# A change to a kernel

A Trainium2 kernel in Tile. Each change is traced through the code before it is run; then its result is given, and at the end why.

## The inputs

From the reference program:

~~~python
D_MODEL = 1024
BATCH = 1
SEQ = 2048
DEPTH = 1
CTX_LEN = 256
GRID_W = 64
N_MIXERS = 4
BRANCH_W = D_MODEL // 2
MIX_W = N_MIXERS * BRANCH_W
HEAD_DIM = 64
N_HEADS_A = BRANCH_W // HEAD_DIM
A_CONV = 4
RG_C = 8.0
B_CONV = 3
C_CONV = 31
POOL_WINDOWS = (2, 4, 8, 16)
POOL_GROUP = BRANCH_W // len(POOL_WINDOWS)
N_IN_SLOTS = 11
IN_W = N_IN_SLOTS * BRANCH_W
RMS_EPS = 1e-6
LN_EPS = 1e-5
kernel_name = "hybrid_parallel_group_flow_backbone"
_drawn_inputs = setup_inputs
def setup_inputs(seed: int = 0) -> dict:
    key = jax.random.key(seed)
    ks = jax.random.split(key, 26)
    f32 = jnp.float32
    nrm = lambda k, shape, s: jax.random.normal(k, shape, f32) * s
    u = jax.random.uniform(ks[12], (DEPTH, 2, BRANCH_W), f32, minval=0.9, maxval=0.999)
    pa = u ** (1.0 / RG_C)
    a_lam = jnp.log(pa) - jnp.log1p(-pa)
    return {
        "x": nrm(ks[0], (BATCH, SEQ, D_MODEL), 1.0),
        "c": nrm(ks[1], (BATCH, D_MODEL), 1.0),
        "ctx": nrm(ks[2], (BATCH, CTX_LEN, D_MODEL), 1.0),
        "c_ctx": nrm(ks[3], (D_MODEL,), 1.0),
        "mod_w": nrm(ks[4], (DEPTH, D_MODEL, 3 * D_MODEL), 0.5 * D_MODEL ** -0.5),
        "mod_b": nrm(ks[5], (DEPTH, 3 * D_MODEL), 0.02),
        "norm_g": 1.0 + nrm(ks[6], (DEPTH, D_MODEL), 0.05),
        "w_in": nrm(ks[7], (DEPTH, D_MODEL, IN_W), D_MODEL ** -0.5),
        "w_out": nrm(ks[8], (DEPTH, MIX_W, D_MODEL), MIX_W ** -0.5),
        "a_conv": nrm(ks[9], (DEPTH, 2, A_CONV, BRANCH_W), A_CONV ** -0.5),
        "a_wr": nrm(ks[10], (DEPTH, 2, N_HEADS_A, HEAD_DIM, HEAD_DIM), HEAD_DIM ** -0.5),
        "a_br": nrm(ks[11], (DEPTH, 2, BRANCH_W), 0.1),
        "a_wi": nrm(ks[13], (DEPTH, 2, N_HEADS_A, HEAD_DIM, HEAD_DIM), HEAD_DIM ** -0.5),
        "a_bi": nrm(ks[14], (DEPTH, 2, BRANCH_W), 0.1),
        "a_lam": a_lam,
        "b_conv": nrm(ks[15], (DEPTH, B_CONV, BRANCH_W), B_CONV ** -0.5),
        "c_conv": nrm(ks[16], (DEPTH, C_CONV, BRANCH_W), C_CONV ** -0.5),
        "c_ln_g": 1.0 + nrm(ks[17], (DEPTH, BRANCH_W), 0.05),
        "c_ln_b": nrm(ks[18], (DEPTH, BRANCH_W), 0.02),
        "c_pw": nrm(ks[19], (DEPTH, BRANCH_W, BRANCH_W), BRANCH_W ** -0.5),
        "c_pw_b": nrm(ks[20], (DEPTH, BRANCH_W), 0.02),
        "d_w": nrm(ks[21], (DEPTH, len(POOL_WINDOWS), POOL_GROUP, POOL_GROUP), POOL_GROUP ** -0.5),
        "d_b": nrm(ks[22], (DEPTH, len(POOL_WINDOWS), POOL_GROUP), 0.02),
        "d_scale": 1.0 + nrm(ks[23], (DEPTH, BRANCH_W), 0.1),
        "final_g": 1.0 + nrm(ks[24], (D_MODEL,), 0.05),
    }
def setup_inputs(seed=0):
    import zlib
    import numpy as np
    out = dict(_drawn_inputs(seed))
    spreads = {}
    factors = {'ctx': 200.0,
     'a_br': 8.0,
     'a_bi': 5.6,
     'c_ln_g': 22.802,
     'c_ln_b': 55.519,
     'c_pw_b': 41.663,
     'd_b': 8.0,
     'd_scale': 6.321,
     'c_ctx': 2.73}
    for name, (base, spread) in spreads.items():
        noise = np.random.default_rng([zlib.crc32(name.encode()), seed]).standard_normal(out[name].shape)
        drawn = base * np.exp(spread * noise) if base else spread * noise
        out[name] = __import__('jax').numpy.asarray(drawn.astype(out[name].dtype))
    for name, factor in factors.items():
        out[name] = (out[name] * factor).astype(out[name].dtype)
    return out
~~~

## The kernel

This version passes the check below.

~~~python
from contextlib import ExitStack
import concourse.bass as bass
import concourse.tile as tile
from concourse import mybir
from concourse.masks import make_identity
from concourse._compat import with_exitstack
F32 = mybir.dt.float32
F32R = mybir.dt.float32r
AF = mybir.ActivationFunctionType
ALU = mybir.AluOpType
MUL, ADD, SUB = ALU.mult, ALU.add, ALU.subtract
P = 128
T = 2048
D = 1024
TC = 256
W = 512
NK = D // P
NQ = W // P
NB = T // 512
GW = 64
GR = T // GW
WINS = (2, 4, 8, 16)
RG_C = 8.0
RMS_EPS = 1e-6
LN_EPS = 1e-5
R_C, R_CK, R_MODB, R_NG, R_ACONV, R_BR, R_BI, R_LAM, R_BCONV, R_CCONV = 0, 2, 4, 10, 12, 20, 22, 24, 26, 29
R_LNG, R_LNB, R_PWB, R_DB, R_DSC, R_ALL = 60, 61, 62, 63, 64, 65
R_EARLY = 12
URGENT = 1000000
JOBS = (
    "X0 Y0 c0 G6 B0 G1 G5 A0 D1 b0 G3 G0 C1 B1 A1 G7 G2 C2 c1 c2 G4 A2 C3 b1 B2 D0 D2 c3 A3 d0 D3 B3 a0 "
    "F2 d1 F0 a1 b2 F3 F1 a2 b3 d2"
)
VA, ZA, BB, BC, BV, ZB, CA, CG, ZC, DV, ZD = range(11)
@with_exitstack
def flow_backbone_kernel(
    ctx: ExitStack, tc: tile.TileContext, x, c, ctx_in, c_ctx, mod_w, mod_b, norm_g, w_in, w_out,
    a_conv, a_wr, a_br, a_wi, a_bi, a_lam, b_conv, c_conv, c_ln_g, c_ln_b, c_pw, c_pw_b,
    d_w, d_b, d_scale, final_g, out,
):
    nc = tc.nc
    PSUM = bass.MemoryType.PSUM
    const = ctx.enter_context(tc.tile_pool(name="const", bufs=1))
    big = ctx.enter_context(tc.tile_pool(name="big", bufs=4))
    mid = ctx.enter_context(tc.tile_pool(name="mid", bufs=3))
    wst_p = ctx.enter_context(tc.tile_pool(name="wst", bufs=2))
    wp = ctx.enter_context(tc.tile_pool(name="wp", bufs=3))
    lru_p = ctx.enter_context(tc.tile_pool(name="lru", bufs=4))
    acc_p = ctx.enter_context(tc.tile_pool(name="acc", bufs=1))
    zp = ctx.enter_context(tc.tile_pool(name="zp", bufs=3))
    bp = ctx.enter_context(tc.tile_pool(name="bp", bufs=2))
    sm = ctx.enter_context(tc.tile_pool(name="sm", bufs=2))
    dram = ctx.enter_context(tc.tile_pool(name="dram", bufs=1, space=bass.MemoryType.DRAM))
    pm = ctx.enter_context(tc.tile_pool(name="pm", bufs=4, space=PSUM))
    pg = ctx.enter_context(tc.tile_pool(name="pg", bufs=2, space=PSUM))
    aux = {}
    def aux_banks(kind):
        if aux:
            aux["scope"].close()
        aux["scope"] = ExitStack()
        pool = tc.tile_pool(name=f"pa{len(aux)}{kind}", bufs=2 if kind == "P" else 1, space=PSUM)
        aux["pool"] = aux["scope"].enter_context(pool)
    ctx.callback(lambda: aux["scope"].close())
    aux_banks("P")
    def l4(name, dt=F32, shape=(P, 1024)):
        return lru_p.tile(list(shape), dt, tag="l4", name=name)
    def z2(name, shape=(P, 512)):
        return zp.tile(list(shape), F32, tag="z2", name=name)
    def b2(name):
        return bp.tile([P, 512], F32, tag="b2", name=name)
    def mid_t(name, shape, dt=F32):
        return mid.tile(list(shape), dt, tag="mid", name=name)
    def main_ps(name):
        return pm.tile([P, 512], F32, tag="pm", name=name)
    def aux_ps(name):
        return aux["pool"].tile([P, 512], F32, tag="pa", name=name)
    def gate_ps(name):
        return pg.tile([P, 512], F32, tag="pg", name=name)
    def follow(later, earlier, reason):
        dep = mybir.DependencyInfo(mybir.DependencyClass.NoSync, mybir.DependencyReason.DATA)
        tc.add_manual_dep(later.ins, earlier.ins.name, dep, reason=reason)
    def split(hi, lo, src, sub=None):
        nc.scalar.activation(hi, src, AF.Copy)
        (sub or nc.vector).tensor_tensor(lo, src, hi.bitcast(F32), op=SUB)
    rows1 = z2("rows1", shape=(R_EARLY, W))
    for eng, r, n, src in (
        (nc.scalar, R_C, 2, c.rearrange("b (h w) -> (b h) w", w=W)),
        (nc.scalar, R_CK, 2, c_ctx.rearrange("(h w) -> h w", w=W)),
        (nc.gpsimd, R_MODB, 6, mod_b.rearrange("l (h w) -> (l h) w", w=W)),
        (nc.gpsimd, R_NG, 2, norm_g.rearrange("l (h w) -> (l h) w", w=W)),
    ):
        with tc.high_priority(offset=3 * URGENT):
            eng.dma_start(rows1[r : r + n, :], src)
    modw_t = [big.tile([P, NK, D], F32, tag="big", name=f"modw{part}") for part in range(2)]
    def load_modw(kk):
        for part in (1, 0):
            e = part * D + 256 * kk
            nc.sync.dma_start(
                modw_t[part][:, :, 256 * kk : 256 * kk + 256],
                mod_w[0, :, e : e + 256].rearrange("(k p) e -> p k e", p=P),
            )
    xs = [[l4(f"xt{i}") for i in range(4)]]
    def load_x(b):
        for i in range(4):
            nc.sync.dma_start(xs[b][i], x[0, (4 * b + i) * P : (4 * b + i + 1) * P, :])
    with tc.high_priority(offset=2 * URGENT):
        load_modw(0)
        load_x(0)
        for kk in range(1, 4):
            load_modw(kk)
    ident = const.tile([P, P], F32, name="ident")
    with tc.high_priority(offset=3 * URGENT):
        make_identity(nc, ident)
    onesm = const.tile([P, P], F32R, name="onesm")
    nc.scalar.activation(onesm, ident, AF.Copy, bias=1.0 / W, scale=0.0)
    fixed = const.tile([P, 4], F32, name="fixed")
    ones2, eps_rms, eps_ln = fixed[:, 0:2], fixed[:, 2:3], fixed[:, 3:4]
    for t, v in ((ones2, 1.0), (eps_rms, RMS_EPS), (eps_ln, LN_EPS)):
        nc.vector.memset(t, v)
    lacks = const.tile([P, sum(w // 2 for w in WINS)], F32, name="lacks")
    lack = []
    for w in WINS:
        at = sum(v // 2 for v in WINS if v < w)
        lack.append(lacks[:, at : at + w // 2])
        for i in range(w // 2):
            nc.gpsimd.memset(lacks[:, at + i : at + i + 1], w / (w // 2 + i))
    pt = const.tile([P, NQ, R_ALL], F32, name="pt")
    def par(r, q):
        return pt[:, q, r : r + 1]
    def transpose_rows(rows, r0, n):
        ps = aux_ps("pps")
        for q in range(NQ):
            nc.tensor.transpose(ps[:, q * P : q * P + n], rows[:, q * P : (q + 1) * P], ident[:n, :n])
        nc.vector.tensor_copy(pt[:, :, r0 : r0 + n], ps.rearrange("p (q n) -> p q n", n=P)[:, :, :n])
    with tc.high_priority(offset=3 * URGENT):
        transpose_rows(rows1, 0, R_EARLY)
    sc = const.tile([P, NK, 2], F32, name="sc")
    schl = const.tile([P, NK, 4], F32R, name="schl")
    pick = const.tile([4, 2], F32, name="pick")
    nc.vector.tensor_tensor(pick, ident[:4, 0:2], ident[:4, 2:4], op=ADD)
    modw_hl = big.tile([P, 2, 2, NK, 256], F32R, tag="big", name="modwhl")
    gk = const.tile([P, NK], F32, name="gk")
    mb = const.tile([P, 24], F32, name="mb")
    with tc.high_priority(offset=3 * URGENT):
        for w in range(2):
            r = R_C + 2 * w
            nc.scalar.activation(sc[:, :, w].rearrange("p (h q) -> p q h", q=NQ), pt[:, :, r : r + 2], AF.Silu)
        split(schl[:, :, 0:2], schl[:, :, 2:4], sc)
    nc.vector.tensor_copy(gk.rearrange("p (h q) -> p q h", q=NQ), pt[:, :, R_NG : R_NG + 2])
    nc.vector.tensor_copy(mb.rearrange("p (h q) -> p q h", q=NQ), pt[:, :, R_MODB : R_MODB + 6])
    mod = const.tile([P, 3, NK, 2], F32, name="mod")
    smul = const.tile([P, NK, 2], F32, name="smul")
    def mod_products(which, w, acc):
        nc.vector.tensor_scalar(acc, w(0), sc[:, 0, which : which + 1], None, op0=MUL)
        for k in range(1, NK):
            nc.vector.scalar_tensor_tensor(acc, w(k), sc[:, k, which : which + 1], acc, op0=MUL, op1=ADD)
    def mod_sums(part, e0, n, which, acc):
        ps = gate_ps("modps")
        for e in range(n):
            nc.tensor.matmul(ps[:, 2 * e : 2 * e + 2], lhsT=acc[:, e * P : (e + 1) * P], rhs=ones2, start=True, stop=True)
        m = part * NK + e0
        nc.vector.tensor_tensor(mod[:, part, e0 : e0 + n, which], ps[:, : 2 * n : 2], mb[:, m : m + n], op=ADD)
    def mod_scale(s, which):
        return nc.vector.scalar_tensor_tensor(smul[:, s, which], mod[:, 1, s, which], 1.0, gk[:, s], op0=ADD, op1=MUL)
    mod_end = [None]
    def modulation_pair(kk):
        cols = slice(256 * kk, 256 * kk + 256)
        ps = aux_ps("modps")[:4, :]
        for part in (1, 0):
            for h in range(2):
                ks = slice(4 * h, 4 * h + 4)
                hi, lo = (modw_hl[:, part, i, ks] for i in range(2))
                split(hi, lo, modw_t[part][:, ks, cols])
                for n, t in enumerate((hi, lo)):
                    for k in range(4):
                        nc.tensor.matmul(
                            ps[:, 256 * part : 256 * part + 256], lhsT=schl[:, 4 * h + k, :], rhs=t[:, k, :],
                            start=(h == 0 and n == 0 and k == 0), stop=(h == 1 and n == 1 and k == 3),
                        )
        row = b2("modrow")[:4, :]
        nc.vector.tensor_copy(row, ps)
        pt2 = aux_ps("modpt")
        for e in range(4):
            nc.tensor.matmul(pt2[:, 2 * e : 2 * e + 2], lhsT=row[:, e * P : (e + 1) * P], rhs=pick, start=True, stop=True)
        e0 = 2 * kk
        for part in (1, 0):
            nc.vector.tensor_tensor(
                mod[:, part, e0 : e0 + 2], pt2[:, 4 * part : 4 * part + 4].rearrange("p (k w) -> p k w", w=2),
                mb[:, part * NK + e0 : part * NK + e0 + 2].unsqueeze(2).broadcast_to([P, 2, 2]), op=ADD,
            )
        for w in range(2):
            mod_end[0] = mod_scale(slice(2 * kk, 2 * kk + 2), w)
    def mod_tile(part, e, which, acc, ws):
        n = NK // len(ws)
        for i, t in enumerate(ws):
            r, col = i * n * P, part * D + e * P
            nc.sync.dma_start(t, mod_w[0, r : r + n * P, col : col + P].rearrange("(k p) e -> p k e", p=P))
        mod_products(which, lambda k: ws[k // n][:, k % n, :], acc)
    def prepare(xs, which, dst, junk, first=None):
        n = len(xs)
        ss = sm.tile([P, 2, 4], F32, tag="ss", name="ss")
        rs = sm.tile([P, 4], F32, tag="rs", name="rs")
        for i in range(n):
            for u in range(2):
                half = xs[i][:, 512 * u : 512 * (u + 1)]
                if first is None and u == 1:
                    nc.vector.scalar_tensor_tensor(junk(i, u), half, 1.0, half, op0=MUL, op1=MUL, accum_out=ss[:, u, i : i + 1])
                else:
                    nc.scalar.activation(junk(i, u), half, AF.Square, accum_out=ss[:, u, i : i + 1])
        ss = ss[:, 0, :], ss[:, 1, :]
        nc.vector.tensor_tensor(ss[0][:, :n], ss[0][:, :n], ss[1][:, :n], op=ADD)
        ss = ss[0]
        nc.scalar.activation(rs[:, :n], ss[:, :n], AF.Sqrt, bias=eps_rms, scale=1.0 / D)
        nc.vector.reciprocal(rs[:, :n], rs[:, :n])
        for i in range(n):
            scaled = nc.vector.tensor_scalar(xs[i], xs[i], rs[:, i : i + 1], None, op0=MUL)
            if first is None:
                follow(scaled, mod_end[0], "the modulation goes first")
        m = n * P
        for kk in range(NK // 2):
            if first is not None:
                with tc.high_priority(offset=URGENT):
                    first(kk)
            hi, lo = dst(kk)
            for u in range(2):
                k = 2 * kk + u
                hf = z2("hf")[:, :m]
                ps = gate_ps("xps") if u == 1 or first is not None else aux_ps("xps")
                src = ps[:, :m]
                for i in range(n):
                    nc.tensor.transpose(ps[:, i * P : (i + 1) * P], xs[i][:, k * P : (k + 1) * P], ident)
                if u == 0 and first is None:
                    nc.vector.tensor_scalar(
                        hf, src, smul[:, k, which : which + 1], mod[:, 0, k, which : which + 1], op0=MUL, op1=ADD
                    )
                else:
                    nc.scalar.activation(
                        hf, src, AF.Identity, bias=mod[:, 0, k, which : which + 1], scale=smul[:, k, which : which + 1]
                    )
                split(hi[:, u], lo[:, u], hf)
    hb = []
    def prepare_block(b, xs, first=None):
        t = big.tile([P, NK, 2, 512], F32R, tag="big", name=f"hb{b}")
        prepare(
            xs, 0, lambda kk: (t[:, 2 * kk : 2 * kk + 2, 0, :], t[:, 2 * kk : 2 * kk + 2, 1, :]),
            lambda i, u: t[:, 2 * i + u, u, :] if b > 0 else gate_ps("xsq"), first,
        )
        hb.append(t)
    def load_w(slot, q, spare=False, sub=None):
        col = slot * W + q * P
        res = []
        with tc.high_priority(offset=URGENT):
            for hf in range(2):
                ws = wst_p.tile([P, 4, P], F32, tag="wst", name="ws")
                r = hf * 512
                nc.sync.dma_start(ws, w_in[0, r : r + 512, col : col + P].rearrange("(k p) e -> p k e", p=P))
                if spare and hf == 1:
                    both = acc_p.tile([P, 2, 4, P], F32R, tag="acc", name="whl")
                    wh, wl = both[:, 0], both[:, 1]
                else:
                    wh = wp.tile([P, 4, P], F32R, tag="wh", name="wh")
                    wl = wp.tile([P, 4, P], F32R, tag="wl", name="wl")
                split(wh, wl, ws, sub)
                res.append((wh, wl))
        return res
    def passes(w, k):
        wh, wl = w[k // 4]
        return ((wh[:, k % 4, :], 0), (wh[:, k % 4, :], 1), (wl[:, k % 4, :], 0))
    def project(slot, q, evac):
        w = load_w(slot, q)
        for pr in range(2):
            ps = [main_ps(f"ps{slot}_{q}_{2 * pr + u}") for u in range(2)]
            for k in range(NK):
                for n, (wk, part) in enumerate(passes(w, k)):
                    for u in range(2):
                        nc.tensor.matmul(
                            ps[u], lhsT=wk, rhs=hb[2 * pr + u][:, k, part, :],
                            start=(k == 0 and n == 0), stop=(k == NK - 1 and n == 2),
                        )
            with tc.high_priority(offset=URGENT):
                for u in range(2):
                    evac(2 * pr + u, ps[u])
    def project_two(jobs, before=lambda b: None):
        ws = [load_w(slot, q, j == 1, nc.gpsimd if len(hb) == 1 else None) for j, (slot, q, _) in enumerate(jobs)]
        for b in range(NB):
            before(b)
            for j, (slot, q, evac) in enumerate(jobs):
                ps = main_ps(f"ps{slot}_{q}_{b}")
                for k in range(NK):
                    for n, (wk, part) in enumerate(passes(ws[j], k)):
                        nc.tensor.matmul(
                            ps, lhsT=wk, rhs=hb[b][:, k, part, :],
                            start=(k == 0 and n == 0), stop=(k == NK - 1 and n == 2),
                        )
                with tc.high_priority(offset=URGENT):
                    evac(b, ps)
    st = const.tile([P, NQ, 2], F32, name="st")
    lasts = const.tile([P, NQ, 2], F32, name="lasts")
    def gate_weights(q):
        gw = bp.tile([P, 4, P], F32, tag="b2", name="gw")
        nc.gpsimd.memset(gw, 0.0)
        for g, src in enumerate((a_wr, a_wi)):
            for hh in range(2):
                s = slice(hh * 64, hh * 64 + 64)
                nc.sync.dma_start(
                    gw[s, :, s].rearrange("p (n g) o -> p n g o", g=2)[:, :, g, :],
                    src[0, :, 2 * q + hh].rearrange("n i o -> i n o"),
                )
        return gw
    def split_gate_weights(q):
        gh = sm.tile([P, 4, P], F32R, tag="gwh", name="gwh", bufs=1)
        gl = sm.tile([P, 4, P], F32R, tag="gwl", name="gwl", bufs=1)
        split(gh, gl, gate_weights(q))
        return gh, gl
    last_act = [None]
    def lru_block(v, base, n, q, d, gw, init, tile4):
        w0 = R_ACONV + 4 * d
        o = base if d == 0 else base + 3
        xc = tile4("xc")
        nc.vector.tensor_scalar(xc, v[:, o : o + n], par(w0, q), None, op0=MUL)
        for k in range(1, 4):
            nc.vector.scalar_tensor_tensor(xc, v[:, o + k : o + k + n], par(w0 + k, q), xc, op0=MUL, op1=ADD)
        if n == TC:
            terms = ((gw, xc),)
        else:
            xh, xl = tile4("xh", F32R), tile4("xl", F32R)
            split(xh, xl, xc)
            terms = ((gw[0], xh), (gw[0], xl), (gw[1], xh))
        sig = []
        for g, bias in ((1, R_BI + d), (0, R_BR + d)):
            pss = []
            for u in range(0, n, 512):
                m = min(512, n - u)
                ps = gate_ps("gps")[:, :m]
                for i, (w, xx) in enumerate(terms):
                    nc.tensor.matmul(
                        ps, lhsT=w[:, 2 * d + g, :], rhs=xx[:, u : u + m], start=(i == 0), stop=(i == len(terms) - 1)
                    )
                pss.append((u, m, ps))
            dst = tile4("gate")
            for u, m, ps in pss:
                nc.scalar.activation(dst[:, u : u + m], ps, AF.Sigmoid, bias=par(bias, q))
            sig.append(dst)
        ig, r = sig
        a = tile4("a")
        nc.scalar.activation(a, r, AF.Exp, scale=nsp8[:, q, d : d + 1])
        nc.scalar.activation(r, r, AF.Tanh, scale=sp8[:, q, d : d + 1])
        nc.vector.tensor_tensor(ig, ig, xc, op=MUL)
        nc.scalar.activation(xc, a, AF.Square)
        nc.vector.scalar_tensor_tensor(xc, xc, 1.0, r, op0=ADD, op1=MUL)
        last_act[0] = nc.scalar.activation(xc, xc, AF.Sqrt)
        nc.vector.tensor_tensor(ig, ig, xc, op=MUL)
        if d == 0:
            nc.vector.tensor_tensor_scan(xc, a, ig, init, op0=MUL, op1=ADD)
        else:
            nc.vector.tensor_tensor_scan(xc[:, ::-1], a[:, ::-1], ig[:, ::-1], init, op0=MUL, op1=ADD)
        return xc
    def dram_t(name):
        return [dram.tile([P, 1024], F32, name=f"{name}_{pr}", tag=f"{name}_{pr}") for pr in range(2)]
    y_d = {(g, q): dram_t(f"y{g}{q}") for g in "abcd" for q in range(NQ)}
    dv_d = [dram_t(f"dv{q}") for q in range(NQ)]
    u_d = [dram.tile([P, 2, T // 2], F32, name=f"u{q}", tag=f"u{q}") for q in range(NQ)]
    cat_d = [dram.tile([P, 4, 16, P], F32, name=f"cat{b}", tag=f"cat{b}") for b in range(NB)]
    def to_cat(b, ch, y):
        nc.gpsimd.dma_start(cat_d[b][:, :, ch, :], y.rearrange("p (i t) -> p i t", t=P))
    def gated(g, q):
        ch = 4 * "abcd".index(g) + q
        def one(b, ps):
            sz = z2("sz")
            nc.scalar.activation(sz, ps, AF.Silu)
            if g == "c":
                nc.gpsimd.dma_start(y_d[g, q][b // 2][:, 512 * (b % 2) : 512 * (b % 2 + 1)], sz)
                return
            yt = z2("yt")
            nc.sync.dma_start(yt, y_d[g, q][b // 2][:, 512 * (b % 2) : 512 * (b % 2 + 1)])
            nc.vector.tensor_tensor(sz, sz, yt, op=MUL)
            to_cat(b, ch, sz)
        return one
    HP = T // 2 + 16
    def c_slots(q):
        v = mid_t("vc", (P, 2, HP))
        nc.gpsimd.memset(v[:, :, 0:8], 0.0)
        nc.gpsimd.memset(v[:, :, HP - 8 : HP], 0.0)
        def planes(b, ps):
            return v[:, :, 8 + 256 * b : 8 + 256 * (b + 1)], ps.rearrange("p (m e) -> p e m", e=2)
        def ev_g(b, ps):
            s, src = planes(b, ps)
            nc.scalar.activation(s, src, AF.Sigmoid)
        def ev_a(b, ps):
            s, src = planes(b, ps)
            nc.vector.tensor_tensor(s, src, s, op=MUL)
        return v, ev_g, ev_a
    def c_conv31(v, q):
        n = T // 2
        x1, x0 = v[:, 0, :], v[:, 1, :]
        even, odd = (lambda j: par(R_CCONV + 2 * j, q)), (lambda j: par(R_CCONV + 2 * j + 1, q))
        bb = aux["pool"].tile([P, n], F32, tag="conv", name="cb")
        nc.vector.tensor_scalar(bb, x1[:, 1 : 1 + n], odd(0), None, op0=MUL)
        for j in range(1, 15):
            nc.vector.scalar_tensor_tensor(bb, x1[:, 1 + j : 1 + j + n], odd(j), bb, op0=MUL, op1=ADD)
        nc.vector.tensor_tensor(x1, x1, x0, op=ADD)
        acc = acc_p.tile([P, n], F32, tag="acc", name="cacc")
        nc.vector.tensor_scalar(acc, x0[:, 0:n], even(0), None, op0=MUL)
        for j in range(1, 16):
            nc.vector.scalar_tensor_tensor(acc, x0[:, j : j + n], even(j), acc, op0=MUL, op1=ADD)
        end = sm.tile([P, 17], F32, tag="cend", name="cend", bufs=1)
        nc.vector.scalar_tensor_tensor(
            end[:, 1:17], x0[:, n : n + 16], 1.0, pt[:, q, R_CCONV : R_CCONV + 31 : 2], op0=MUL, op1=MUL, accum_out=end[:, 0:1]
        )
        nc.vector.tensor_tensor(x0[:, 0:n], acc, bb, op=ADD)
        nc.gpsimd.dma_start(u_d[q][:, 0, :], x0[:, 0:n])
        nc.vector.scalar_tensor_tensor(acc[:, : n - 1], x1[:, 1:n], csum[:, q, 0:1], acc[:, 1:n], op0=MUL, op1=SUB)
        nc.vector.scalar_tensor_tensor(
            acc[:, n - 1 : n], x1[:, n : n + 1], csum[:, q, 0:1], end[:, 0:1], op0=MUL, op1=SUB
        )
        for j in range(1, 16):
            nc.vector.scalar_tensor_tensor(acc, x1[:, 1 + j : 1 + j + n], csum[:, q, j : j + 1], acc, op0=MUL, op1=ADD)
        nc.vector.tensor_tensor(acc, acc, bb, op=SUB)
        nc.gpsimd.dma_start(u_d[q][:, 1, :], acc)
    def group_c(q):
        v, ev_g, ev_a = c_slots(q)
        project(CG, q, ev_g)
        project(CA, q, ev_a)
        c_conv31(v, q)
    with tc.high_priority(offset=URGENT):
        prepare_block(0, xs[0], modulation_pair)
    def mid_pair():
        xm = [mid_t(f"xm{i}", (P, 2, D)) for i in range(2)]
        return [xm[i // 2][:, i % 2, :] for i in range(4)]
    xs.append(mid_pair())
    load_x(1)
    xs.append([l4(f"xt{i}") for i in range(4)])
    load_x(2)
    xs.append(mid_pair())
    load_x(3)
    def next_block(b):
        if b > 0:
            with tc.high_priority(offset=URGENT):
                prepare_block(b, xs[b])
    v0, ev_g, ev_a = c_slots(0)
    project_two([(CG, 0, ev_g), (CA, 0, ev_a)], next_block)
    rows2 = z2("rows2", shape=(R_ALL - R_EARLY, W))
    for r, n, src in (
        (R_ACONV, 8, a_conv.rearrange("l n k w -> (l n k) w")), (R_BR, 2, a_br.rearrange("l n w -> (l n) w")),
        (R_BI, 2, a_bi.rearrange("l n w -> (l n) w")), (R_LAM, 2, a_lam.rearrange("l n w -> (l n) w")),
        (R_BCONV, 3, b_conv.rearrange("l k w -> (l k) w")), (R_CCONV, 31, c_conv.rearrange("l k w -> (l k) w")),
        (R_LNG, 1, c_ln_g), (R_LNB, 1, c_ln_b), (R_PWB, 1, c_pw_b), (R_DB, 1, d_b.rearrange("l g w -> l (g w)")),
        (R_DSC, 1, d_scale),
    ):
        nc.sync.dma_start(rows2[r - R_EARLY : r - R_EARLY + n, :], src)
    transpose_rows(rows2, R_EARLY, R_ALL - R_EARLY)
    csum = const.tile([P, NQ, 16], F32, name="csum")
    nc.vector.tensor_copy(csum, pt[:, :, R_CCONV : R_CCONV + 31 : 2])
    nc.vector.tensor_tensor(csum[:, :, :15], csum[:, :, :15], pt[:, :, R_CCONV + 1 : R_CCONV + 31 : 2], op=ADD)
    lam = pt[:, :, R_LAM : R_LAM + 2]
    sp8 = const.tile([P, NQ, 2], F32, name="sp8")
    nsp8 = const.tile([P, NQ, 2], F32, name="nsp8")
    softplus = const.tile([P, 3, NQ, 2], F32, name="softplus")
    l1, l2, l3 = (softplus[:, i] for i in range(3))
    nc.scalar.activation(l1, lam, AF.Abs)
    nc.scalar.activation(l1, l1, AF.Exp, scale=-1.0)
    nc.vector.tensor_scalar(l2, l1, 2.0, None, op0=ADD)
    nc.vector.reciprocal(l2, l2)
    nc.vector.tensor_tensor(l1, l1, l2, op=MUL)
    nc.vector.tensor_tensor(l2, l1, l1, op=MUL)
    nc.vector.memset(l3, 1.0 / 19.0)
    for n in (17, 15, 13, 11, 9, 7, 5, 3, 1):
        nc.vector.tensor_tensor(l3, l3, l2, op=MUL)
        nc.vector.tensor_scalar(l3, l3, 1.0 / n, None, op0=ADD)
    nc.vector.tensor_tensor(l3, l3, l1, op=MUL)
    nc.vector.tensor_scalar(l2, lam, -1.0, 0.0, op0=MUL, op1=ALU.max)
    nc.vector.scalar_tensor_tensor(l3, l3, 2.0, l2, op0=MUL, op1=ADD)
    nc.vector.tensor_scalar(sp8, l3, RG_C, None, op0=MUL)
    nc.vector.tensor_scalar(nsp8, l3, -RG_C, None, op0=MUL)
    def context():
        def ctx_tiles():
            t = l4("lctx", shape=(P, 4, TC))
            it = iter(range(4))
            return lambda name: t[:, next(it), :]
        ct = [l4(f"ct{i}") for i in range(2)]
        for i in range(2):
            nc.sync.dma_start(ct[i], ctx_in[0, i * P : (i + 1) * P, :])
        hc = [mid_t(f"hc{i}", (P, 4, 2, TC), F32R) for i in range(2)]
        def dst(kk):
            t = hc[kk // 2][:, 2 * (kk % 2) : 2 * (kk % 2) + 2]
            return t[:, :, 0, :], t[:, :, 1, :]
        with tc.high_priority(offset=URGENT):
            prepare(ct, 1, dst, lambda i, u: gate_ps("xsq"))
        vx = []
        for q in range(NQ):
            w = load_w(VA, q)
            if q % 2 == 0:
                vx.append(l4("vctx", shape=(P, 2, 6 + TC)))
                nc.gpsimd.memset(vx[-1], 0.0)
            ps = aux_ps("psc")[:, :TC]
            for k in range(NK):
                for n, (wk, part) in enumerate(passes(w, k)):
                    nc.tensor.matmul(
                        ps, lhsT=wk, rhs=hc[k // 4][:, k % 4, part, :],
                        start=(k == 0 and n == 0), stop=(k == NK - 1 and n == 2),
                    )
            with tc.high_priority(offset=URGENT):
                nc.scalar.activation(vx[-1][:, q % 2, 3 : 3 + TC], ps, AF.Copy)
        for q in range(NQ):
            gw = gate_weights(q)
            for d in range(2):
                y = lru_block(vx[q // 2][:, q % 2, :], 0, TC, q, d, gw, 0.0, ctx_tiles())
                nc.vector.tensor_copy(st[:, q, d : d + 1], y[:, TC - 1 : TC] if d == 0 else y[:, 0:1])
    def group_a(q):
        v = mid_t("va", (P, T + 6))
        nc.gpsimd.memset(v[:, 0:3], 0.0)
        nc.gpsimd.memset(v[:, T + 3 : T + 6], 0.0)
        def evac(b, ps):
            nc.scalar.activation(v[:, 3 + 512 * b : 3 + 512 * (b + 1)], ps, AF.Copy)
        project(VA, q, evac)
        gw = split_gate_weights(q)
        last, lastb = lasts[:, q, 0:1], lasts[:, q, 1:2]
        for pr in range(2):
            y = lru_block(v, 1024 * pr, 1024, q, 0, gw, st[:, q, 0:1] if pr == 0 else last, l4)
            if pr == 0:
                nc.vector.tensor_copy(last, y[:, 1023:1024])
            nc.gpsimd.dma_start(y_d["a", q][pr], y)
        for pr in (1, 0):
            y = lru_block(v, 1024 * pr, 1024, q, 1, gw, st[:, q, 1:2] if pr == 1 else lastb, l4)
            if pr == 1:
                nc.vector.tensor_copy(lastb, y[:, 0:1])
            for u in range(2):
                s = slice(512 * u, 512 * (u + 1))
                yf = b2("yf2")
                nc.sync.dma_start(yf, y_d["a", q][pr][:, s])
                nc.vector.tensor_tensor(yf, y[:, s], yf, op=ADD)
                nc.gpsimd.dma_start(y_d["a", q][pr][:, s], yf)
    def group_b(q):
        v = mid_t("vb", (P, T + 2))
        nc.gpsimd.memset(v[:, 0:1], 0.0)
        nc.gpsimd.memset(v[:, T + 1 : T + 2], 0.0)
        def ev_c(b, ps):
            nc.scalar.activation(v[:, 1 + 512 * b : 1 + 512 * (b + 1)], ps, AF.Copy)
        def ev_v(b, ps):
            s = v[:, 1 + 512 * b : 1 + 512 * (b + 1)]
            nc.vector.tensor_tensor(s, ps, s, op=MUL)
        def ev_b(b, ps):
            o = 512 * b
            cv = z2("cvb")
            nc.vector.tensor_scalar(cv, v[:, o : o + 512], par(R_BCONV, q), None, op0=MUL)
            for k in (1, 2):
                nc.vector.scalar_tensor_tensor(cv, v[:, o + k : o + k + 512], par(R_BCONV + k, q), cv, op0=MUL, op1=ADD)
            nc.vector.tensor_tensor(cv, ps, cv, op=MUL)
            nc.gpsimd.dma_start(y_d["b", q][b // 2][:, 512 * (b % 2) : 512 * (b % 2 + 1)], cv)
        project(BC, q, ev_c)
        project(BV, q, ev_v)
        project(BB, q, ev_b)
    def group_d(q):
        h = WINS[q] // 2
        g = mid_t("gd", (P, GR, GW))
        gf = g.rearrange("p r c -> p (r c)")
        def evac(b, ps):
            s = slice(512 * b, 512 * (b + 1))
            nc.scalar.activation(gf[:, s], ps, AF.Copy)
            if b % 2 == 1:
                s = slice(512 * (b - 1), 512 * (b + 1))
                nc.gpsimd.dma_start(dv_d[q][b // 2], gf[:, s])
        project(DV, q, evac)
        dw = sm.tile([P, P], F32, tag="dw", name="dw", bufs=1)
        nc.gpsimd.dma_start(dw, d_w[0, q])
        for rows, n in ((False, GW), (True, GR)):
            def cut(t, lo, hi):
                return t.rearrange("p r c -> p (r c)")[:, lo * GW : hi * GW] if rows else t[:, :, lo:hi]
            def back(t):
                return t[:, ::-1] if rows else t[:, :, ::-1]
            if h > 1:
                pre = acc_p.tile([P, h - 1, GW] if rows else [P, GR, h - 1], F32, tag="acc", name="pre")
                nc.vector.tensor_copy(cut(pre, 0, h - 1), cut(g, 0, h - 1))
                k = 1
                while k < h - 1:
                    upper = back(cut(pre, k, h - 1))
                    nc.vector.tensor_tensor(upper, upper, back(cut(pre, 0, h - 1 - k)), op=ADD)
                    k *= 2
            k = 1
            while k < h:
                nc.vector.tensor_tensor(cut(g, 0, n - k), cut(g, 0, n - k), cut(g, k, n), op=ADD)
                k *= 2
            upper = back(cut(g, h, n))
            nc.vector.tensor_tensor(upper, upper, back(cut(g, 0, n - h)), op=ADD)
            if h > 1:
                nc.vector.tensor_tensor(cut(g, 1, h), cut(g, 1, h), cut(pre, 0, h - 1), op=ADD)
            for lo, hi, f in ((0, h, lack[q]), (n - h + 1, n, lack[q][:, :0:-1])):
                if hi > lo:
                    m = hi - lo
                    ff = f.unsqueeze(2).broadcast_to([P, m, GW]) if rows else f.unsqueeze(1).broadcast_to([P, GR, m])
                    e = g[:, lo:hi, :] if rows else g[:, :, lo:hi]
                    nc.vector.tensor_tensor(e, e, ff, op=MUL)
        dbs = sm.tile([P, 1], F32, tag="dbs", name="dbs")
        nc.vector.tensor_tensor(dbs, par(R_DB, q), par(R_DSC, q), op=MUL)
        for b in range(NB):
            o, s = 512 * (b % 2), gf[:, 512 * b : 512 * (b + 1)]
            dv = b2("dvr")
            nc.sync.dma_start(dv, dv_d[q][b // 2][:, o : o + 512])
            nc.vector.scalar_tensor_tensor(s, s, 1.0 / (4 * h * h), dv, op0=MUL, op1=SUB)
            ps = gate_ps("dps")
            nc.tensor.matmul(ps, lhsT=dw, rhs=s, start=True, stop=True)
            nc.scalar.activation(s, ps, AF.Identity, bias=dbs, scale=par(R_DSC, q))
            nc.gpsimd.dma_start(y_d["d", q][b // 2][:, o : o + 512], s)
    pw = []
    def finish_c(b):
        if not pw:
            for i in range(NQ):
                ws = wst_p.tile([P, W], F32, tag="wst", name="pws")
                load = nc.scalar.dma_start(ws, c_pw[0, i * P : (i + 1) * P, :])
                follow(load, last_act[0], "the tiles of the recurrence are free after its last block")
                t = l4("pw", F32R, (P, 2, W))
                nc.scalar.activation(t[:, 0, :], ws, AF.Copy)
                nc.vector.tensor_tensor(t[:, 1, :], ws, t[:, 0, :].bitcast(F32), op=SUB)
                pw.append(t)
        if True:
            o = 512 * (b % 2)
            u = mid_t("uc", (P, NQ, 512))
            uf = u.rearrange("p q t -> p (q t)")
            for q in range(NQ):
                nc.sync.dma_start(u[:, q, :].rearrange("p (e m) -> p e m", e=2), u_d[q][:, :, 256 * b : 256 * (b + 1)])
            def column_mean(name, src, t):
                nc.vector.tensor_tensor(t[:, :1024], src[:, :1024], src[:, 1024:], op=ADD)
                nc.vector.tensor_tensor(t[:, :512], t[:, :512], t[:, 512:1024], op=ADD)
                hl = acc_p.tile([P, 2, 512], F32R, tag="acc", name="hl")
                split(hl[:, 0, :], hl[:, 1, :], t[:, :512])
                ps = aux_ps(name)
                for i in range(2):
                    nc.tensor.matmul(ps, lhsT=onesm, rhs=hl[:, i, :], start=(i == 0), stop=(i == 1))
                return ps
            s = mid_t("us", (P, T))
            mu = column_mean("mups", uf, s)
            for q in range(NQ):
                nc.vector.tensor_tensor(u[:, q, :], u[:, q, :], mu, op=SUB)
            nc.scalar.activation(s, uf, AF.Square)
            var = column_mean("varps", s, s)
            rs = s[:, :512]
            nc.scalar.activation(rs, var, AF.Sqrt, bias=eps_ln)
            nc.vector.reciprocal(rs, rs)
            for q in range(NQ):
                nc.vector.tensor_tensor(u[:, q, :], u[:, q, :], rs, op=MUL)
                nc.scalar.activation(u[:, q, :], u[:, q, :], AF.Silu, bias=par(R_LNB, q), scale=par(R_LNG, q))
            hi = mid_t("uh", (P, NQ, 512), F32R)
            lo = mid_t("ul", (P, NQ, 512), F32R)
            for q in range(NQ):
                split(hi[:, q, :], lo[:, q, :], u[:, q, :])
            for e in range(NQ):
                ps = aux_ps("pwps")
                es = slice(e * P, (e + 1) * P)
                for q in range(NQ):
                    for n, (w, a) in enumerate(((0, hi), (0, lo), (1, hi))):
                        nc.tensor.matmul(
                            ps, lhsT=pw[q][:, w, es], rhs=a[:, q, :], start=(q == 0 and n == 0), stop=(q == NQ - 1 and n == 2)
                        )
                y, zt = u[:, e, :], b2("zt")
                nc.sync.dma_start(zt, y_d["c", e][b // 2][:, o : o + 512])
                nc.scalar.activation(
                    y.rearrange("p (m e) -> p e m", e=2), ps.rearrange("p (e m) -> p e m", e=2), AF.Identity, bias=par(R_PWB, e)
                )
                nc.vector.tensor_tensor(y, y, zt, op=MUL)
                to_cat(b, 8 + e, y)
    def gate_mod(e):
        acc = sm.tile([P, P], F32, tag="macc", name="macc", bufs=1)
        mod_tile(2, e, 0, acc, [b2("mws").rearrange("p (k e) -> p k e", e=P) for _ in range(2)])
        mod_sums(2, e, 1, 0, acc)
    Z = {"a": ZA, "b": ZB, "c": ZC, "d": ZD}
    def z(g, q):
        project(Z[g], q, gated(g, q))
    run = {
        "A": group_a, "B": group_b, "C": group_c, "D": group_d, "F": finish_c, "G": gate_mod,
        "X": lambda _: context(), "Y": lambda _: c_conv31(v0, 0),
    }
    todo = JOBS.split()
    FIRST_F = next(job for job in todo if job[0] == "F")
    for job in todo:
        q = int(job[1])
        if job == "Y0":
            aux_banks("C")
        elif job == FIRST_F:
            aux_banks("P")
        if job[0] in "abcd":
            z(job[0], q)
        else:
            run[job[0]](q)
    gps = aux_ps("gateT")
    gcol = sm.tile([P, NK], F32, tag="gcol", name="gcol", bufs=1)
    nc.vector.tensor_copy(gcol, mod[:, 2, :, 0])
    nc.tensor.transpose(gps[:NK, :P], gcol, ident)
    grow = sm.tile([NK, P], F32, tag="grow", name="grow", bufs=1)
    nc.vector.tensor_copy(grow, gps[:NK, :P])
    gd = dram.tile([NK, P], F32, name="gd", tag="gd")
    nc.sync.dma_start(gd, grow)
    project_two([(ZD, 3, gated("d", 3)), (ZA, 3, gated("a", 3))])
    GO = (1, 2, 3, 0)
    wo = {}
    for g in GO:
        t = big.tile([P, NQ, 2, D], F32R, tag="big", name=f"wo{g}")
        for q in range(NQ):
            for hf in range(2):
                s = slice(512 * hf, 512 * (hf + 1))
                with tc.high_priority(offset=URGENT):
                    ws = b2("wos") if hf and g in (3, 0) else wst_p.tile([P, 512], F32, tag="wst", name="wos")
                    nc.sync.dma_start(ws, w_out[0, (4 * g + q) * P : (4 * g + q + 1) * P, s])
                    split(t[:, q, 0, s], t[:, q, 1, s], ws)
        wo[g] = t
    gf = mid_t("gf", (P, 2, D))
    gate, fg = gf[:, 0, :], gf[:, 1, :]
    nc.sync.dma_start(gate, gd.rearrange("k p -> (k p)").unsqueeze(0).broadcast_to([P, D]))
    nc.sync.dma_start(fg, final_g.unsqueeze(0).broadcast_to([P, D]))
    for i in range(16):
        ps = [main_ps(f"yps{i}_{u}") for u in range(2)]
        xt = l4("xo")
        nc.sync.dma_start(xt, x[0, i * P : (i + 1) * P, :])
        last = i == 15
        parts = []
        if i == 0:
            first = [mid_t(f"c{h}0", (P, 4, 4, P), F32R) for h in "hl"]
        for j, g in enumerate(GO):
            if i > 0:
                ct = z2("cto", shape=(P, 4, P))
            else:
                if j % 2 == 0:
                    ct2 = l4("cto2", shape=(P, 2, 4, P))
                ct = ct2[:, j % 2]
            nc.sync.dma_start(ct, cat_d[i // 4][:, i % 4, 4 * g : 4 * g + 4, :])
            if i == 0:
                ch, cl = first[0][:, j], first[1][:, j]
            elif last and j == 3:
                both = acc_p.tile([P, 2, 4, P], F32R, tag="acc", name="chl")
                ch, cl = both[:, 0], both[:, 1]
            else:
                ch = wp.tile([P, 4, P], F32R, tag="wh", name="ch")
                cl = wp.tile([P, 4, P], F32R, tag="wl", name="cl")
            with tc.high_priority(offset=2 * URGENT if i == 0 else URGENT):
                split(ch, cl, ct)
            parts += [
                (a[:, q, :], wo[g][:, q, part, :]) for q in range(NQ) for a, part in ((ch, 0), (ch, 1), (cl, 0))
            ]
        yt = l4("yo")
        ss = sm.tile([P, 2], F32, tag="oss", name="oss")
        rs = sm.tile([P, 1], F32, tag="ors", name="ors")
        hs = [slice(512 * u, 512 * (u + 1)) for u in range(2)]
        for us in ((0,), (1,)) if last else ((0, 1),):
            for n, (a, w) in enumerate(parts):
                for u in us:
                    nc.tensor.matmul(ps[u], lhsT=a, rhs=w[:, hs[u]], start=(n == 0), stop=(n == len(parts) - 1))
            s = slice(512 * us[0], 512 * (us[-1] + 1))
            for u in us:
                nc.vector.tensor_tensor(yt[:, hs[u]], ps[u], gate[:, hs[u]], op=MUL)
            nc.vector.tensor_tensor(xt[:, s], xt[:, s], yt[:, s], op=ADD)
            nc.scalar.activation(yt[:, s], xt[:, s], AF.Square, accum_out=ss[:, us[0] : us[0] + 1])
        if last:
            nc.vector.tensor_tensor(ss[:, 0:1], ss[:, 0:1], ss[:, 1:2], op=ADD)
        nc.scalar.activation(rs, ss[:, 0:1], AF.Sqrt, bias=eps_rms, scale=1.0 / D)
        nc.vector.reciprocal(rs, rs)
        for s in hs if last else (slice(0, D),):
            nc.vector.scalar_tensor_tensor(xt[:, s], xt[:, s], rs, fg[:, s], op0=MUL, op1=MUL)
            nc.sync.dma_start(out[0, i * P : (i + 1) * P, s], xt[:, s])
_INS = ["x", "c", "ctx", "c_ctx", "mod_w", "mod_b", "norm_g", "w_in", "w_out", "a_conv", "a_wr", "a_br", "a_wi",
        "a_bi", "a_lam", "b_conv", "c_conv", "c_ln_g", "c_ln_b", "c_pw", "c_pw_b", "d_w", "d_b", "d_scale", "final_g"]
_OUTS = [((1, T, D), "float32")]
def kernel(**inputs):
    import numpy as _np
    import concourse.bacc as _bacc
    import concourse.tile as _tile
    from concourse import mybir as _mybir
    from concourse.bass_utils import run_bass_kernel_spmd as _run
    nc = _bacc.Bacc("TRN2", target_bir_lowering=False, num_devices=1)
    arrays, args = {}, []
    named = [(n, _np.ascontiguousarray(inputs[n])) for n in _INS]
    for name, a in named:
        arrays[f"in_{name}_dram"] = a
        args.append(nc.dram_tensor(f"in_{name}_dram", a.shape, _mybir.dt.from_np(a.dtype), kind="ExternalInput").ap())
    for i, (shape, dtype) in enumerate(_OUTS):
        dt = _mybir.dt.from_np(_np.dtype(dtype))
        args.append(nc.dram_tensor(f"out_{i}_dram", shape, dt, kind="ExternalOutput").ap())
    with _tile.TileContext(nc, schedule_with_timeline_sim=True) as tc:
        flow_backbone_kernel(tc, *args)
    r = _run(nc, [arrays], core_ids=[0])
    got = tuple(r.results[0][f"out_{i}_dram"] for i in range(len(_OUTS)))
    return got[0]
~~~

## The check

Each version is built for the chip and then run in the instruction-level simulator with its race detector on. The run must end, and the outputs must be finite and agree with the reference within bounds. A version can fail by a data race, a semaphore race, a deadlock, NaN or inf, wrong values, a read of memory that it has not written, or a refusal by the build. The simulator fills memory that was never written with NaN and refuses most reads of bytes that still belong to an earlier tile. Tile gives a tile its slot at its first write; tiles of one tag take their slots in the order in which the code first writes them, while other ready work may be reordered; a deadlock over slots is found when the kernel is built.

## Change 1, to the kernel above

~~~diff
--- before.py
+++ after.py
@@ -49,6 +49,7 @@
     acc_p = ctx.enter_context(tc.tile_pool(name="acc", bufs=1))
     zp = ctx.enter_context(tc.tile_pool(name="zp", bufs=3))
     bp = ctx.enter_context(tc.tile_pool(name="bp", bufs=2))
+    gp = ctx.enter_context(tc.tile_pool(name="gp", bufs=1))
     sm = ctx.enter_context(tc.tile_pool(name="sm", bufs=2))
     dram = ctx.enter_context(tc.tile_pool(name="dram", bufs=1, space=bass.MemoryType.DRAM))
     pm = ctx.enter_context(tc.tile_pool(name="pm", bufs=4, space=PSUM))
@@ -82,6 +83,9 @@
     def split(hi, lo, src, sub=None):
         nc.scalar.activation(hi, src, AF.Copy)
         (sub or nc.vector).tensor_tensor(lo, src, hi.bitcast(F32), op=SUB)
+    lacks = const.tile([P, 32], F32, name="lacks")
+    ident = const.tile([P, P], F32, name="ident")
+    onesm = const.tile([P, P], F32R, name="onesm")
     rows1 = z2("rows1", shape=(R_EARLY, W))
     for eng, r, n, src in (
         (nc.scalar, R_C, 2, c.rearrange("b (h w) -> (b h) w", w=W)),
@@ -108,16 +112,13 @@
         load_x(0)
         for kk in range(1, 4):
             load_modw(kk)
-    ident = const.tile([P, P], F32, name="ident")
     with tc.high_priority(offset=3 * URGENT):
         make_identity(nc, ident)
-    onesm = const.tile([P, P], F32R, name="onesm")
     nc.scalar.activation(onesm, ident, AF.Copy, bias=1.0 / W, scale=0.0)
     fixed = const.tile([P, 4], F32, name="fixed")
     ones2, eps_rms, eps_ln = fixed[:, 0:2], fixed[:, 2:3], fixed[:, 3:4]
     for t, v in ((ones2, 1.0), (eps_rms, RMS_EPS), (eps_ln, LN_EPS)):
         nc.vector.memset(t, v)
-    lacks = const.tile([P, sum(w // 2 for w in WINS)], F32, name="lacks")
     lack = []
     for w in WINS:
         at = sum(v // 2 for v in WINS if v < w)
@@ -308,8 +309,8 @@
                 )
         return gw
     def split_gate_weights(q):
-        gh = sm.tile([P, 4, P], F32R, tag="gwh", name="gwh", bufs=1)
-        gl = sm.tile([P, 4, P], F32R, tag="gwl", name="gwl", bufs=1)
+        gh = gp.tile([P, 4, P], F32R, tag="gwh", name="gwh")
+        gl = gp.tile([P, 4, P], F32R, tag="gwl", name="gwl")
         split(gh, gl, gate_weights(q))
         return gh, gl
     last_act = [None]
@@ -376,11 +377,11 @@
             nc.vector.tensor_tensor(sz, sz, yt, op=MUL)
             to_cat(b, ch, sz)
         return one
-    HP = T // 2 + 16
+    HP = T // 2 + 32
     def c_slots(q):
         v = mid_t("vc", (P, 2, HP))
         nc.gpsimd.memset(v[:, :, 0:8], 0.0)
-        nc.gpsimd.memset(v[:, :, HP - 8 : HP], 0.0)
+        nc.gpsimd.memset(v[:, :, 8 + T // 2 : 16 + T // 2], 0.0)
         def planes(b, ps):
             return v[:, :, 8 + 256 * b : 8 + 256 * (b + 1)], ps.rearrange("p (m e) -> p e m", e=2)
         def ev_g(b, ps):
@@ -392,7 +393,7 @@
         return v, ev_g, ev_a
     def c_conv31(v, q):
         n = T // 2
-        x1, x0 = v[:, 0, :], v[:, 1, :]
+        x1, x0 = v[:, 0, : n + 16], v[:, 1, : n + 16]
         even, odd = (lambda j: par(R_CCONV + 2 * j, q)), (lambda j: par(R_CCONV + 2 * j + 1, q))
         bb = aux["pool"].tile([P, n], F32, tag="conv", name="cb")
         nc.vector.tensor_scalar(bb, x1[:, 1 : 1 + n], odd(0), None, op0=MUL)
@@ -455,7 +456,7 @@
     lam = pt[:, :, R_LAM : R_LAM + 2]
     sp8 = const.tile([P, NQ, 2], F32, name="sp8")
     nsp8 = const.tile([P, NQ, 2], F32, name="nsp8")
-    softplus = const.tile([P, 3, NQ, 2], F32, name="softplus")
+    softplus = const.tile([P, 7, NQ, 2], F32, name="softplus")
     l1, l2, l3 = (softplus[:, i] for i in range(3))
     nc.scalar.activation(l1, lam, AF.Abs)
     nc.scalar.activation(l1, l1, AF.Exp, scale=-1.0)
@@ -561,7 +562,7 @@
                 s = slice(512 * (b - 1), 512 * (b + 1))
                 nc.gpsimd.dma_start(dv_d[q][b // 2], gf[:, s])
         project(DV, q, evac)
-        dw = sm.tile([P, P], F32, tag="dw", name="dw", bufs=1)
+        dw = gp.tile([P, P], F32, tag="dw", name="dw")
         nc.gpsimd.dma_start(dw, d_w[0, q])
         for rows, n in ((False, GW), (True, GR)):
             def cut(t, lo, hi):
@@ -659,7 +660,7 @@
                 nc.vector.tensor_tensor(y, y, zt, op=MUL)
                 to_cat(b, 8 + e, y)
     def gate_mod(e):
-        acc = sm.tile([P, P], F32, tag="macc", name="macc", bufs=1)
+        acc = gp.tile([P, P], F32, tag="row", name="macc")
         mod_tile(2, e, 0, acc, [b2("mws").rearrange("p (k e) -> p k e", e=P) for _ in range(2)])
         mod_sums(2, e, 1, 0, acc)
     Z = {"a": ZA, "b": ZB, "c": ZC, "d": ZD}
@@ -685,7 +686,7 @@
     gcol = sm.tile([P, NK], F32, tag="gcol", name="gcol", bufs=1)
     nc.vector.tensor_copy(gcol, mod[:, 2, :, 0])
     nc.tensor.transpose(gps[:NK, :P], gcol, ident)
-    grow = sm.tile([NK, P], F32, tag="grow", name="grow", bufs=1)
+    grow = gp.tile([NK, P], F32, tag="row", name="grow")
     nc.vector.tensor_copy(grow, gps[:NK, :P])
     gd = dram.tile([NK, P], F32, name="gd", tag="gd")
     nc.sync.dma_start(gd, grow)
~~~

### Trace

1. The hunks, in order:
   - a new SBUF pool `gp` with bufs=1, entered between `bp` and `sm`
   - `lacks`, `ident` and `onesm` are declared earlier, and `lacks` goes from 15 to 32 columns
   - the old declarations of those three are removed, while their writes stay where they were
   - `gwh` and `gwl` move from `sm` with bufs=1 to `gp`
   - `HP` goes from 1040 to 1056, and the right-hand memset of `vc` gets explicit bounds
   - `x1` and `x0` are cut to `n + 16` columns
   - `softplus` goes from 3 to 7 planes
   - `dw` moves to `gp`
   - `macc` moves to `gp` under tag "row"
   - `grow` moves to `gp` under the same tag "row".

2. Space, in bytes per partition with small tiles padded to 32. First the old total.
   - const: ident 512, onesm 512, fixed 32, lacks 64, pt 1056, sc 64, schl 128, pick 32, gk 32, mb 96, mod 192, smul 64, st 32, lasts 32, csum 256, sp8 32, nsp8 32, softplus 96. Sum 3264.
   - big: 4 x 32768 = 131072.
   - mid: 3 x 8320 = 24960. `vc` is the largest at 2 x 1040 x 4; `va` is 8216.
   - wst 4096; wp 2 x 3 x 2048 = 12288; lru 16384; acc 4096; zp 6144; bp 4096.
   - sm: ss 64, rs 64, gwh 2048, gwl 2048, cend 96, dw 512, dbs 64, macc 512, gcol 32, grow 512, oss 64, ors 64. Sum 6080.
   - Total 212480.

3. The new total.
   - const: lacks 128 (+64) and softplus 7 x 32 = 224 (+128), giving 3456.
   - mid: `vc` is 2 x 1056 x 4 = 8448, times 3 = 25344 (+384).
   - sm loses 2048 + 2048 + 512 + 512 + 512 = 5632 and keeps 448.
   - gp: gwh 2048, gwl 2048, dw 512, row 512, giving 5120.
   - Net: +192 + 384 - 5632 + 5120 = +64, so 212544.

   The Trainium skill's SBUF page gives 224 KiB less 16 KiB of descriptor scratch, about 208 KiB, which is 212992. The margin is a few hundred bytes, 64 less than it was. It is thin but positive. The shared "row" tag is what pays for the padding.

4. Moved declarations. Is anything read before it is written, or written under an older name? A `const` tile takes its slot at its first write, not at `tile()`. `ident` is still first written by `make_identity(nc, ident)` and first read by the `onesm` activation and by `transpose_rows(rows1, 0, R_EARLY)`, both later in the code. The old declarations are deleted, so no second tile of the same name replaces the first. `onesm` is written by the same activation, with scale 0.0 and bias 1/512. These orders are unchanged.

5. `lacks` at 32 columns. Offsets `at` are 0, 1, 3 and 7 for w = 2, 4, 8, 16. The memsets cover at..at + w//2 - 1, so the last is column 14. Columns 15 to 31 are never written. Can a read reach them? The readers use `lack[q]`, a slice of width w//2, and `lack[q][:, :0:-1]`, reversed within that slice. For q=3 it covers columns 7 to 14, and reversed 14 down to 8. For q=0 the reversed piece has no elements and `if hi > lo` (64 > 64) skips it. No line reads all of `lacks`.

6. `softplus` at 7 planes. `l1, l2, l3 = (softplus[:, i] for i in range(3))` still unpacks three values. Planes 3 to 6 have neither writer nor reader. `l1` is written by the Abs, `l2` by the add of 2.0, and `l3` by the memset, each before its reads.

7. `vc` writes. The left memset covers 0:8 of both planes. The right one covers 8 + 1024 : 16 + 1024, that is 1032:1040, the same columns as the old HP - 8 : HP. `planes` writes 8 + 256b : 264 + 256b: b=0 gives 8:264, b=2 gives 520:776, b=3 gives 776:1032. Together 0:1040 is covered without a hole. Columns 1040:1056 hold no data.

8. `vc` reads. Does a convolution step reach 1040 or beyond? `n = T // 2` stands before `x1, x0 = v[:, 0, : n + 16], v[:, 1, : n + 16]`, so each view has columns 0:1040.
   - odd taps: `x1[:, 1 + j : 1 + j + n]` with j=0 reads 1:1025, j=7 reads 8:1032, and j=14 reads 15:1039
   - `tensor_tensor(x1, x1, x0)` covers 0:1040, and with the old `:` on an HP of 1056 it would have taken in the tail; the new bound keeps it out
   - even taps: `x0[:, j : j + n]` with j=15 reads 15:1039
   - `end`: `x0[:, n : n + 16]` reads 1024:1040, with 16 weights from `R_CCONV : R_CCONV + 31 : 2`
   - final loop: `x1[:, 1 + j : 1 + j + n]` with j=15 reads 16:1040, exactly to the edge.

   Both users, `group_c` and job Y0 through `v0`, go through this function. Every number read is the one read before, and the unwritten tail stays untouched.

9. Plane distance. `x1` and `x0` both start on the same partition and differ only by a free-dimension offset, now 4224 bytes instead of 4160. Both are multiples of 4, so fp32 alignment holds. The evacuation writes `v[:, :, lo:hi]` as [P, 2, 256] against a PSUM view [P, e, m] of the same shape. It has one partition step from dim 0 and is legal for ScalarE and VectorE.

10. `gwh` and `gwl` in `gp`. Each keeps its own tag and one slot. `split_gate_weights(q)` writes the pair once per A job (A0, A1, A2, A3), and the matmuls of `lru_block` read it. The write for A1 waits for the last matmul of A0, as with bufs=1 in `sm`. Shapes and F32R dtype are unchanged, and no other tag in `gp` shares those slots.

11. `dw` in `gp`, tag "dw". It has one slot and is loaded by `nc.gpsimd.dma_start(dw, d_w[0, q])` in D1, D0, D2 and D3. Each load waits for the preceding `dps` matmuls. Nothing new holds this slot.

12. Tag "row" now serves `macc` and `grow` with one slot. Can `grow` wait on something that waits on `grow`? In `JOBS` all eight G jobs run in the order G6, G5, G3, G0, G7, G2, G4... with G1 after G6, and every one precedes the `gcol` code. Each `macc` is written by `mod_products` and last read by the matmul in `mod_sums`, after which it is free. `grow` is written by a copy of `gps`, which comes from `gcol`, which reads `mod[:, 2, :, 0]`, which needs all eight `mod_sums`. So the last matmul that reads the last `macc` is already upstream of the write of `grow`. The slot wait adds no new cycle. No tile of tag "row" follows `grow`, whose only reader is the store to `gd`.

13. Bytes of "row". `macc` is [128, 128] fp32 and `grow` [8, 128] fp32, both 512 bytes per partition. `grow` writes partitions 0:8 over the full row before its store reads them, so old `macc` data is never read through it.

14. Name clash for `gp`? The local names nearby are `gps`, `gf`, `g`, `gw`, `gh` and `gl`. None rebinds `gp`, so the closures in `split_gate_weights`, `group_d` and `gate_mod` see the pool. PSUM pools `pm`, `pg` and the aux banks are untouched.

15. Weighing. The computed values are the same, the padding is never read, and the merged tag follows an order that the data already imposes. The riskiest new access is the full-width `tensor_tensor(x1, x1, x0, op=ADD)` beside the unwritten tail, closed by the `: n + 16` cut. What risk remains is the space total, a few hundred bytes under the limit with growth of 64. The forecast is that the version builds and agrees with the reference.

Verdict before the run: it passes the check (chance of passing: 93 in 100).

### Result

The version passed the check. It also gave the right result on a Trainium2 chip.

## Why change 1 passed

A near version read memory that it had not written, or went out of bounds:

~~~text
RuntimeError: Attempt to read data for sbuf tensor vc_547 (id: 51) accessed memory that's potentially conflicting with
  - xm1_528 (line 73, id: 44)
~~~

From that version to this one:

~~~diff
--- before.py
+++ after.py
@@ -394,5 +394,5 @@
     def c_conv31(v, q):
         n = T // 2
-        x1, x0 = v[:, 0, :], v[:, 1, :]
+        x1, x0 = v[:, 0, : n + 16], v[:, 1, : n + 16]
         even, odd = (lambda j: par(R_CCONV + 2 * j, q)), (lambda j: par(R_CCONV + 2 * j + 1, q))
         bb = aux["pool"].tile([P, n], F32, tag="conv", name="cb")
@@ -457,5 +457,5 @@
     sp8 = const.tile([P, NQ, 2], F32, name="sp8")
     nsp8 = const.tile([P, NQ, 2], F32, name="nsp8")
-    softplus = const.tile([P, 3, NQ, 2], F32, name="softplus")
+    softplus = const.tile([P, 7, NQ, 2], F32, name="softplus")
     l1, l2, l3 = (softplus[:, i] for i in range(3))
     nc.scalar.activation(l1, lam, AF.Abs)
~~~

The weak point is `nc.vector.tensor_tensor(x1, x1, x0, op=ADD)` in `c_conv31`, the one instruction there that takes both views whole. `HP` is now 1056, but the memsets of `c_slots` and the evacuations fill only columns 0:1040 of each plane. `x1, x0 = v[:, 0, : n + 16], v[:, 1, : n + 16]` cuts the views to 1040, exactly the written part. Every other read is sliced with `n`, and the furthest end at 1040.

The near version kept `v[:, 0, :]` and `v[:, 1, :]`, so the addition read columns 1040:1056 too, bytes 4160:4224 and 8384:8448 of the tile. Its message says a read of `vc_547` met memory of `xm1_528`, an earlier tile of the same tag `mid`. An `xm` tile has 8192 bytes, so if both start at the slot's base the hit is the tail of `x1`. The message names the two tiles, not the instruction; by elimination this addition is the only read in the code past column 1040.

The deciding rule is the checker's: it refuses most reads of bytes that still belong to an earlier tile, an addition's among them. In the kernel before the change, `HP` was 1040, so the full-width view had no tail. The `softplus` hunk only adds planes nobody uses. By the code, the sums left in the tail reach no output; the near version on a chip: not run.

The trace in hindsight. The forecast was right. Step 8 decided it: it singled out the full-width addition and said "the new bound keeps it out", which is what the near run shows. Steps 5 and 6 close the other unwritten columns. The space sums recount to 212480 before and 212544 after, a few hundred bytes below the limit of about 208 KiB, and the build's acceptance agrees with that. The pass also settles the doubt about `macc` and `grow` sharing tag "row" in one slot: no deadlock over the slot was found.

To carry over. When a tile is padded wider than its initialised columns, look for every instruction that takes a whole plane with `:` and check that its view is cut to the written width, even if no later read uses the padding.
